# A change to a kernel

A Trainium2 kernel in Tile for eight cores. Each change is traced through the code before it is run; then its result is given, and at the end why.

## The inputs

From the reference program:

~~~python
D_MODEL = 2048
BATCH = 1
SEQ = 512
DEPTH = 1
D_MIX = D_MODEL
D_LRU = D_MIX // 2
D_RWKV = D_MIX - D_LRU
LRU_HEADS = 4
LRU_BLOCK = D_LRU // LRU_HEADS
LRU_CONV = 4
LRU_C = 8.0
RWKV_HEAD = 64
RWKV_HEADS = D_RWKV // RWKV_HEAD
LORA_W = 64
LORA_A = 64
LORA_V = 32
LORA_G = 160
N_SHIFT = 3 * D_RWKV + LORA_W + LORA_A + LORA_G
D_IN = 2 * D_LRU + N_SHIFT
D_FF = 3 * D_MODEL
FFN_CONV = 3
D_PLE = 256
RMS_EPS = 1e-6
LNX_EPS = 64e-5
kernel_name = 'hybrid_rglru_rwkv7_parallel_heads'
~~~

The reference program's inputs, by name, type and shape, before any split over the cores:

~~~text
x: bfloat16 [1, 512, 2048]
p: bfloat16 [1, 1, 512, 256]
ln_mix: bfloat16 [1, 2048]
w_in: bfloat16 [1, 2048, 5408]
w_in_vres: bfloat16 [0, 2048, 32]
mu_shift: bfloat16 [1, 3360]
mu_shift_vres: bfloat16 [0, 32]
conv_a_w: bfloat16 [1, 4, 1024]
conv_a_b: bfloat16 [1, 1024]
lru_wx: bfloat16 [1, 4, 256, 256]
lru_bx: bfloat16 [1, 1024]
lru_wa: bfloat16 [1, 4, 256, 256]
lru_ba: bfloat16 [1, 1024]
lru_lambda: bfloat16 [1, 1024]
lru_norm: bfloat16 [1, 1024]
rwkv_w0: bfloat16 [1, 1024]
rwkv_w2: bfloat16 [1, 64, 1024]
rwkv_a0: bfloat16 [1, 1024]
rwkv_a2: bfloat16 [1, 64, 1024]
rwkv_v0: bfloat16 [0, 1024]
rwkv_v2: bfloat16 [0, 32, 1024]
rwkv_g2: bfloat16 [1, 160, 1024]
rwkv_kk: bfloat16 [1, 1024]
rwkv_ka: bfloat16 [1, 1024]
rwkv_rk: bfloat16 [1, 16, 64]
rwkv_lnx_w: bfloat16 [1, 1024]
rwkv_lnx_b: bfloat16 [1, 1024]
w_o: bfloat16 [1, 2048, 2048]
ln_ffn: bfloat16 [1, 2048]
w_gate: bfloat16 [1, 2048, 6144]
w_up: bfloat16 [1, 2048, 6144]
conv_f_w: bfloat16 [1, 3, 6144]
conv_f_b: bfloat16 [1, 6144]
w_down: bfloat16 [1, 6144, 2048]
ln_ple: bfloat16 [1, 2048]
w_ple_gate: bfloat16 [1, 2048, 2048]
w_ple_proj: bfloat16 [1, 256, 2048]
ln_ple_post: bfloat16 [1, 2048]
ln_final: bfloat16 [2048]
~~~

## The kernel

This version passes the check below. Parts that the changes do not touch are left out, as marked.

~~~python
from contextlib import ExitStack
import concourse.bass as bass
from concourse import mybir
F32 = mybir.dt.float32
F32R = mybir.dt.float32r
F16 = mybir.dt.float16
BF = mybir.dt.bfloat16
I32 = mybir.dt.int32
ALU = mybir.AluOpType
ACT = mybir.ActivationFunctionType
X = mybir.AxisListType.X
ALL8 = ("core_a", "core_b", "hbm")
GROUPS = [list(range(8))]
S = 512
TN = 256
NH = S // TN
NJ = TN // 128
C = 64
SA = 2.0 ** -3
SB = 2.0 ** -4
SF = 2.0 ** -5
SP = 2.0 ** -10
EM = 0.6065306597126334
def input_shard_spec():
    v = (None, ALL8)
    spec = {k: v for k in ("lru_lambda", "lru_norm", "lru_bx", "lru_ba", "rwkv_w0", "rwkv_a0", "rwkv_kk",
                           "rwkv_ka", "rwkv_lnx_w", "rwkv_lnx_b", "ln_ffn", "ln_ple", "ln_ple_post", "conv_f_b")}
    spec["ln_final"] = (ALL8,)
    spec["rwkv_rk"] = (None, ALL8, None)
    for k in ("rwkv_w2", "rwkv_a2", "rwkv_g2", "w_o", "w_gate", "w_up", "w_down", "w_ple_gate", "w_ple_proj", "conv_f_w"):
        spec[k] = (None, None, ALL8)
    spec["lru_wx"] = (None, ("core_a", "core_b"), None, "hbm")
    spec["lru_wa"] = (None, ("core_a", "core_b"), None, "hbm")
    return spec
def kernel(tc, ins, outs):
    nc = tc.nc
    out = outs[0]
    V, A, G, PE = nc.vector, nc.scalar, nc.gpsimd, nc.tensor
    def act(o, i, f, **kw):
        return A.activation(o, i, f, **kw)
    def tt(o, a, b, op, eng=None):
        return (eng or V).tensor_tensor(out=o, in0=a, in1=b, op=op)
    def ts(o, a, s1, s2, op0, op1, eng=None):
        return (eng or V).tensor_scalar(out=o, in0=a, scalar1=s1, scalar2=s2, op0=op0, op1=op1)
    def stt(o, a, s, b, op0, op1):
        return V.scalar_tensor_tensor(out=o, in0=a, scalar=s, in1=b, op0=op0, op1=op1)
    MUL, ADD, SUB, MAX, POW = ALU.mult, ALU.add, ALU.subtract, ALU.max, ALU.pow
    with tc.sbuf_pool(name="cst", bufs=1) as cst, tc.sbuf_pool(name="wts", bufs=1) as wts, \
            tc.sbuf_pool(name="hb", bufs=1) as hb, tc.sbuf_pool(name="sml", bufs=2) as sml, \
            tc.psum_pool(name="pz0", bufs=1) as pz0, tc.psum_pool(name="pz1", bufs=1) as pz1, tc.psum_pool(name="pwk0", bufs=2) as pwk0, \
            tc.psum_pool(name="pwk1", bufs=2) as pwk1, tc.psum_pool(name="psm0", bufs=1) as psm0, \
            tc.psum_pool(name="psm1", bufs=1) as psm1, ExitStack() as es:
        pwk, psm, pz = (pwk0, pwk1), (psm0, psm1), (pz0, pz1)
        half = [0]
        nmm = [0]
        def ps_mm():
            nmm[0] += 1
            if nmm[0] % 2:
                return pz[nmm[0] // 2 % 2].tile([128, 2, TN], F32, name="mm")
            return pwk[half[0]].tile([128, 2, TN], F32, name="wk")
        def ps_z():
            return pz[half[0]].tile([128, 2, TN], F32, name="mm")
        def ps_wk(shape=(128, 512), dt=F32):
            return pwk[half[0]].tile(list(shape), dt, name="wk")
        def ps_sm(shape, dt=F32):
            return psm[half[0]].tile(shape, dt, name="sm")
        tmo = es.enter_context(tc.sbuf_pool(name="tmo", bufs=1))
        stage1 = ExitStack()
        wt1 = stage1.enter_context(tc.sbuf_pool(name="wt1", bufs=1))
        lrp = stage1.enter_context(tc.sbuf_pool(name="lrp", bufs=1))
        tm0x = ExitStack()
        tm0 = tm0x.enter_context(tc.sbuf_pool(name="tm0", bufs=1, side="right"))
        tm1x = ExitStack()
        tm1 = tm1x.enter_context(tc.sbuf_pool(name="tm1", bufs=1))
        xpool = ExitStack()
        big = xpool.enter_context(tc.sbuf_pool(name="xpool", bufs=1))
        spid = nc.sync.partition_id()
        warm = cst.tile([1, 2], F32, name="warm")
        V.memset(warm[:], 0.0)
        act(warm[:, 0:1], warm[:, 1:2], ACT.Exp)
        idf = cst.tile([128, 128], F32, name="idf")
        G.memset(idf[:], 1.0)
        G.affine_select(out=idf[:], in_=idf[:], pattern=[[-1, 128]], compare_op=ALU.is_equal, fill=0.0, base=0, channel_multiplier=1)
        idb = cst.tile([128, 128], BF, name="idb")
        V.tensor_copy(idb[:], idf[:])
        win = ins["w_in"][0].rearrange("(k p) n -> p k n", p=128)
        tab = cst.tile([1, 8], F32, name="tab")
        V.memset(tab[:], 1.0)
        V.memset(tab[:, 0:1], 0.0)
        pmask = cst.tile([65, 1], F32, name="pmask")
        V.memset(pmask[:], 1.0)
        xo65 = wt1.tile([128, 2048], BF, name="xp")[0:65, :]
        nc.sync.dma_start(xo65[1:65, :], ins["x"][0, bass.ds(spid * 64, 64), :])
        nc.sync.dma_start(xo65[0:1, :], ins["x"][0, bass.ds(((spid + 7) % 8) * 64 + 63, 1), :])
        nc.sync.dma_start(pmask[0:1, 0:1], tab[0:1, bass.ds(spid, 1)])
        rowA = cst.tile([32, 128], BF, name="rowA")
        V.memset(rowA[:], 0.0)
        nc.scalar.dma_start(rowA[0:16, :], ins["ln_mix"][0, :].rearrange("(k p) -> k p", p=128))
        nc.scalar.dma_start(rowA[16:18, :], ins["mu_shift"][0, 3072:3328].rearrange("(a n) -> a n", a=2))
        nc.scalar.dma_start(rowA[18:19, 0:32], ins["mu_shift"][0:1, 3328:3360])
        rowB = cst.tile([32, 128], BF, name="rowB")
        rowC = cst.tile([32, 128], BF, name="rowC")
        V.memset(rowB[:], 0.0)
        nrow = [0]
        col = {}
        def addrows(name, n, ap, row, eng):
            r = nrow[0]
            eng.dma_start(row[r % 32:r % 32 + n, 0:ap.shape[-1]], ap)
            col[name] = r
            nrow[0] += n
        names = ("mu_rkv", "mu_l0", "mu_l2", "cw0", "cw1", "cb0", "cb1")
        for nm, n in zip(names, (3, 2, 1, 4, 4, 1, 1)):
            col[nm] = nrow[0]
            nrow[0] += n
        for i, nm in enumerate(("rwkv_w0", "rwkv_a0", "rwkv_kk", "rwkv_ka", "lru_bx", "lru_ba", "lru_lambda", "lru_norm")):
            addrows(nm, 1, ins[nm][:, :], rowB, nc.scalar if i % 2 else G)
        addrows("rk", 1, ins["rwkv_rk"][:, :, :].rearrange("a h n -> a (h n)"), rowB, nc.scalar)
        addrows("lnx_w", 1, ins["rwkv_lnx_w"][:, :], rowB, G)
        addrows("lnx_b", 1, ins["rwkv_lnx_b"][:, :], rowB, nc.scalar)
        gpid = nc.gpsimd.partition_id()
        gown = gpid * 128
# ... lines 122 to 132 left out
        w_l = wt1.tile([128, 16, 384], BF, name="w3")[:, :, 0:288]
        w_z = {}
        zoff = {"k": sown + 3072, "r": sown + 2048, "v": sown + 4096, "xo": sown, "xn": soth, "y": sown + 1024}
        for nm in ("k", "r", "v"):
            w_z[nm] = wt1.tile([128, 16, 128], BF, name="w_" + nm)[:]
        w2 = wts.tile([128, 128], BF, name="w2")
        g2 = wts.tile([128, 2, 128], BF, name="g2")
        lwx = wts.tile([128, 2, 128], BF, name="lwx")
        lwa = wts.tile([128, 2, 128], BF, name="lwa")
        sbit = (spid % 2) * 128
        nbit = (1 - (spid % 2)) * 128
        def gate(dst, src):
            V.tensor_copy(dst, src)
        def load_z(nm):
            nc.sync.dma_start(w_z[nm], win[:, :, bass.ds(zoff[nm], 128)])
        def load_w(stage, src=None):
            if stage == 0:
                nc.sync.dma_start(w_l, win[:, :, 5120:5408])
                load_z("k")
            elif stage == 1:
                gate(w_z["r"][0:1, 0, 0:1], src)
                load_z("r")
                gate(w_z["v"][0:1, 0, 0:1], src)
                gate(w2[0:1, 0:1], src)
                nc.sync.dma_start(w2[0:64, :], ins["rwkv_w2"][0])
                nc.sync.dma_start(w2[64:128, :], ins["rwkv_a2"][0])
                nc.sync.dma_start(g2[:, 0, :], ins["rwkv_g2"][0, 0:128, :])
                nc.sync.dma_start(g2[0:32, 1, :], ins["rwkv_g2"][0, 128:160, :])
                load_z("v")
            else:
                w3 = wt1.tile([128, 16, 384], BF, name="w3")
                for i, nm in enumerate(("xo", "xn", "y")):
                    w_z[nm] = w3[:, :, i * 128:(i + 1) * 128]
                gate(w_z["xo"][0:1, 0, 0:1], src)
                gate(w_z["xn"][0:1, 0, 0:1], src)
                gate(w_z["y"][0:1, 0, 0:1], src)
                gate(lwx[0:1, 0, 0:1], src)
                load_z("xo")
                load_z("xn")
                for t, nm in ((lwx, "lru_wx"), (lwa, "lru_wa")):
                    nc.sync.dma_start(t[:, 0, :], ins[nm][0, 0, bass.ds(sbit, 128), :])
                    nc.sync.dma_start(t[:, 1, :], ins[nm][0, 0, bass.ds(nbit, 128), :])
                load_z("y")
        load_w(0)
        idr = cst.tile([128, 128], F32R, name="idr")
        V.tensor_copy(idr[:], idf[:])
        id64 = cst.tile([128, 64], F32, name="id64")
        tt(id64[:], idf[:, 0:64], idf[:, 64:128], ADD)
        id16 = cst.tile([128, 128], F16, name="id16")
        V.tensor_copy(id16[:], idf[:])
        up = cst.tile([128, 128], F16, name="up")
        G.memset(up[:], 1.0)
        G.affine_select(out=up[:], in_=up[:], pattern=[[1, 128]], compare_op=ALU.is_gt, fill=0.0, base=0, channel_multiplier=-1)
        def block_mask(b):
            n = 128 // b
            t = cst.tile([128, 128], F16, name=f"bm{b}")
            G.memset(t[:], 1.0)
            v3 = t[:].rearrange("p (n b) -> p n b", b=b)
            G.affine_select(out=v3, in_=v3, pattern=[[-b, n], [0, b]], compare_op=ALU.is_ge, fill=0.0, base=0, channel_multiplier=1)
            G.affine_select(out=v3, in_=v3, pattern=[[b, n], [0, b]], compare_op=ALU.is_ge, fill=0.0, base=b - 1, channel_multiplier=-1)
            return t
        bm16, bm64 = block_mask(16), block_mask(64)
        gm = cst.tile([128, 4, 128], F16, name="gm")
        tt(gm[:, 0, :], up[:], bm64[:], MUL)
        tt(gm[:, 2, :], up[:], bm64[:], MUL)
        V.tensor_copy(gm[:, 1, :], gm[:, 0, :])
        tt(gm[:, 1, :], gm[:, 0, :], id16[:], ADD)
        V.tensor_copy(gm[:, 3, :], gm[:, 1, :])
        off16 = cst.tile([128, 128], F16, name="off16")
        tt(off16[:], bm64[:], bm16[:], SUB)
        bdf = cst.tile([128, 128], F32R, name="bdf")
        V.tensor_copy(bdf[:], bm64[:])
        ones = cst.tile([128, 128], F32, name="ones")
        V.memset(ones[:], 1.0)
        oneb = cst.tile([128, 1], BF, name="oneb")
        V.memset(oneb[:], 1.0)
        smask = cst.tile([128, TN], F32, name="smask")
        V.memset(smask[:], 1.0)
        V.memset(smask[:].rearrange("p (n c) -> p n c", c=C)[:, :, 0:1], 0.0)
        pA = ps_sm([128, 32], BF)
        PE.transpose(pA[:], rowA[:], idb[0:32, 0:32])
        gmix = cst.tile([128, 32], F32, name="gmix")
        V.tensor_copy(gmix[:], pA[:])
        omul = cst.tile([128, 3], F32, name="omul")
        ts(omul[:], gmix[:, 16:19], -1.0, 1.0, MUL, ADD)
        pc = cst.tile([128, 64], F32, name="pc")
        def P(name, i=0):
            r = col[name] + i
            return pc[:, r:r + 1]
        phalf = cst.tile([128, 2], F32, name="phalf")
        V.memset(phalf[:, 0:1], 0.5)
        V.memset(phalf[:, 1:2], -0.5)
        def pwr(o, a, i):
            sh = list(a.shape)
            e = phalf[0:sh[0], i:i + 1]
            for _ in sh[2:]:
                e = e.unsqueeze(1)
            return G.tensor_tensor(out=o, in0=a, in1=e.to_broadcast(sh), op=POW)
        def gather(name, dst, src, pattern):
            with tc.collective(replica_groups=GROUPS, shared_outs=[dst], sems=1) as cc:
                inc = cc.remote_dma_broadcast_einops(dst, src, remote_sem=cc.sems[0], repeat=pattern)
                cc.wait_inc(cc.sems[0], inc, acquire=[dst])
        def gather2(dst, src, sdst, ssrc):
            with tc.collective(replica_groups=GROUPS, shared_outs=[dst, sdst], sems=2) as cc:
                i2 = cc.remote_dma_broadcast_einops(sdst, ssrc, remote_sem=cc.sems[1], repeat="R p f -> S (R p) f")
                i1 = cc.remote_dma_broadcast_einops(dst, src, remote_sem=cc.sems[0], repeat="R p f -> S p R f")
                cc.wait_inc(cc.sems[1], i2, acquire=[sdst])
                cc.wait_inc(cc.sems[0], i1, acquire=[dst])
        ss65 = cst.tile([65, 1], F32, name="ss65")
        rs65 = cst.tile([128, 1], F32, name="rs65")
        v65 = cst.tile([128, 1], F32, name="v65")
        V.memset(v65[:], 1.0)
        j65 = tm1.tile([128, 4, 4, 128], F16, name="gmat")[:].rearrange("p a b n -> p (a b n)")
        ss65b = cst.tile([65, 1], F32, name="ss65b")
        act(j65[0:65, 0:1152], xo65[:, 0:1152], ACT.Square, accum_out=ss65[:])
        V.scalar_tensor_tensor(out=j65[0:65, 1152:2048], in0=xo65[:, 1152:2048], scalar=1.0, in1=xo65[:, 1152:2048],
                               op0=MUL, op1=MUL, accum_out=ss65b[:])
# ... lines 250 to 253 left out
        dg65 = cst.tile([65, 65], F16, name="dg65")
        ts(dg65[:], idf[0:65, 0:65], rs65[0:65, :], None, MUL, ALU.bypass)
        uTo = big.tile([128, 65, 16], F16, name="uTo")
        for kb, kn in ((0, 7), (7, 7), (14, 2)):
            p = ps_mm()
            p3 = p[:].rearrange("p a n -> p (a n)")[:, 0:kn * 65].rearrange("p (k n) -> p k n", k=kn)
            for k in range(kn):
                PE.matmul(p3[:, k, :], lhsT=xo65[:, (kb + k) * 128:(kb + k + 1) * 128], rhs=dg65[:], start=True, stop=True)
            tt(uTo[:].rearrange("p n k -> p k n")[:, kb:kb + kn, :], p3, gmix[:, kb:kb + kn].unsqueeze(2).to_broadcast([128, kn, 65]), MUL)
        uT = wt1.tile([128, 8, 64, 16], F16, name="uT")
        lz = wt1.tile([128, 8, 192], F16, name="lz")
        uTv, uTs = uT[:].rearrange("p r n k -> p r (n k)"), uTo[:, 1:65, :].rearrange("p n k -> p (n k)")
        with tc.collective(replica_groups=GROUPS, shared_outs=[uTv, lz[:]], sems=2) as cc:
            i1 = cc.remote_dma_broadcast_einops(uTv, uTs, remote_sem=cc.sems[0], repeat="R p f -> S p R f")
            lsrc = big.tile([128, 3, 64], F16, name="lsrc")
            V.memset(lsrc[:], 0.0)
            lsh = big.tile([128, 3, 64], F32, name="lsh")
# ... lines 271 to 275 left out
            for i, m in ((0, 128), (1, 128), (2, 32)):
                mui = gmix[0:m, 16 + i:17 + i]
                l = lsh[0:m, i, :]
                act(l, p3[0:m, i, 1:65], ACT.Copy, scale=omul[0:m, i:i + 1])
                stt(l, p3[0:m, i, 0:64], mui, l, MUL, ADD)
                if i == 0:
                    act(lsrc[0:64, 0, :], l[0:64, :], ACT.Tanh)
                    V.tensor_copy(lsrc[64:128, 0, :], l[64:128, :])
                else:
                    act(l, l, ACT.Tanh, scale=0.5)
                    ts(lsrc[0:m, i, :], l, 0.5, 0.5, MUL, ADD)
            i2 = cc.remote_dma_broadcast_einops(lz[:], lsrc[:].rearrange("p a n -> p (a n)"), remote_sem=cc.sems[1], repeat="R p f -> S p R f")
            cc.wait_inc(cc.sems[0], i1, acquire=[uTv])
            cc.wait_inc(cc.sems[1], i2, acquire=[lz[:]])
        load_w(1, lsrc[0:1, 2, 0:1])
        load_w(2, lz[0:1, 0, 0:1])
        pB = ps_sm([128, 32], BF)
        PE.transpose(pB[:], rowB[:], idb[0:32, 0:32])
        V.tensor_copy(pc[:, 0:32], pB[:])
        dcw = wt1.tile([128, 8, 128], BF, name="dcw")
        for i in range(8):
            ts(dcw[:, i, :], idb[:], P(f"cw{i // 4}", i % 4), None, MUL, ALU.bypass)
        NDER = [0]
        der = cst.tile([128, 32], F32, name="der")
        def D(n=1):
            r = NDER[0]
            NDER[0] += n
            return der[:, r:r + n]
        mu_all = pc[:, col["mu_rkv"]:col["mu_rkv"] + 6]
        omu = D(6)
        ts(omu, mu_all, -1.0, 1.0, MUL, ADD)
        hbx, hba, hw0, ha0 = D(), D(), D(), D()
        for o, nm in ((hbx, "lru_bx"), (hba, "lru_ba"), (hw0, "rwkv_w0"), (ha0, "rwkv_a0")):
            ts(o, P(nm), 0.5, None, MUL, ALU.bypass)
        oka = D()
        ts(oka, P("rwkv_ka"), -0.5, 1.0, MUL, ADD)
# ... lines 312 to 334 left out
        xp = wt1.tile([128, 2048], BF, name="xp")
        xown, pin = (xp[:, i * 1024:(i + 1) * 1024].rearrange("p (t n) -> p t n", t=4) for i in range(2))
        gate(xown[0:1, 0, 0:1], lz[0:1, 0, 0:1])
        gate(pin[0:1, 0, 0:1], lz[0:1, 0, 0:1])
        gate(rowC[0:1, 0:1], lz[0:1, 0, 0:1])
        nc.sync.dma_start(xown, ins["x"][0].rearrange("(t p) n -> p t n", p=128)[:, :, bass.ds(spid * 256, 256)])
        nc.sync.dma_start(pin, ins["p"][0, 0].rearrange("(t p) n -> p t n", p=128))
        w_o = wts.tile([128, 16, 256], BF, name="w_o")
        gate(w_o[0:1, 0, 0:1], lz[0:1, 0, 0:1])
        nc.sync.dma_start(w_o[:], ins["w_o"][0].rearrange("(k p) n -> p k n", p=128))
        for nm in ("ln_ffn", "ln_ple", "ln_ple_post"):
            addrows(nm, 2, ins[nm][0, :].rearrange("(k p) -> k p", p=128), rowC, nc.sync)
        addrows("ln_final", 2, ins["ln_final"][:].rearrange("(k p) -> k p", p=128), rowC, nc.sync)
        addrows("cfw", 18, ins["conv_f_w"][0, :, :].rearrange("j (m p) -> (j m) p", p=128), rowC, nc.sync)
        addrows("cfb", 6, ins["conv_f_b"][0, :].rearrange("(m p) -> m p", p=128), rowC, nc.sync)
        zlast = hb.tile([128, 6], F32, name="zlast")
        xprev = hb.tile([128, 2, 3], F16, name="xprev")
        hlast = hb.tile([128, 1], F32, name="hlast")
        V.memset(hlast[:], 0.0)
        gprev = hb.tile([128, 6, 2], F32, name="gprev")
        V.memset(gprev[:], 0.0)
        s16 = [hb.tile([128, 64], F16, name=f"s16_{i}") for i in range(S // C + 1)]
        V.memset(s16[0][:], 0.0)
        xT = hb.tile([128, 2, S], BF, name="xT")
        h1 = hb.tile([128, 2, S], F32, name="h1")
        def stat_row(sqs, nm):
            p = ps_sm([1, TN])
            for i, q in enumerate(sqs):
                PE.matmul(p[:], lhsT=oneb[:], rhs=q, start=i == 0, stop=i == len(sqs) - 1)
            return p
        def bcast_rstd(st8, div, eps, scale, nm):
            p = ps_sm([128, NJ])
            for j in range(NJ):
                PE.matmul(p[:, j:j + 1], lhsT=st8[:, j * 128:(j + 1) * 128], rhs=ones[0:8, 0:1], start=True, stop=True)
            v = sml.tile([128, NJ], F32, name=f"bv{half[0]}")
            ts(v[:], p[:], 1.0 / div, eps, MUL, ADD)
            r = sml.tile([128, NJ], F32, name=f"br{half[0]}")
            pwr(r[:], v[:], 1)
            if scale != 1.0:
                ts(r[:], r[:], scale, None, MUL, ALU.bypass)
            return bcast_cols(r, nm)
        def bcast_cols(r, nm):
            rx = cur[0].tile([128, NJ, 128], F32R, name="rx")
            V.tensor_copy(rx[:], r[:].unsqueeze(2).to_broadcast([128, NJ, 128]))
            p = ps_sm([128, TN])
            for j in range(NJ):
                PE.matmul(p[:, j * 128:(j + 1) * 128], lhsT=rx[:, j, :], rhs=idr[:], start=True, stop=True)
            o = cur[0].tile([128, TN], F32, name="rb", bufs=3)
            A.copy(o[:], p[:])
            return o
        cur = [None]
        zpp = [None]
        def zproj(w, hf, first):
            if first:
                zpp[0] = ps_z()
            o = ps_wk()[:, 0:TN] if first is None else zpp[0][:, 0 if first else 1, :]
            for k in range(16):
                PE.matmul(o.rearrange("p (r n) -> p r n", r=4), lhsT=w[:, k, :], rhs=uT[:, 4 * hf:4 * hf + 4, :, k],
                          start=k == 0, stop=k == 15)
            return o
        def shifted(i, p, hf, o, m=128):
            a = hf * TN
            mui = pc[0:m, col["mu_rkv"] + i:col["mu_rkv"] + i + 1]
            t = TS()
            act(t[0:m, :], p, ACT.Copy, scale=omu[0:m, i:i + 1])
            stt(o[:, 1:TN], p[:, 0:TN - 1], mui, t[0:m, 1:TN], MUL, ADD)
            if hf == 0:
                V.tensor_copy(o[:, 0:1], t[0:m, 0:1])
                V.tensor_copy(zlast[0:m, i:i + 1], p[:, TN - 1:TN])
            else:
                stt(o[:, 0:1], zlast[0:m, i:i + 1], mui, t[0:m, 0:1], MUL, ADD)
        def T32(nm):
            return cur[0].tile([128, TN], F32, name=nm)
        def TL():
            return lrp.tile([128, TN], F32, name="ringl", bufs=6)
        def TS():
            return cur[0].tile([128, TN], F32, name="ring", bufs=5)
        def mixer(hf):
            a = hf * TN
            tmp = cur[0]
            half[0] = hf
            kz, rz, vz = T32("kz"), T32("rz"), T32("vz")
            zk = zproj(w_z["k"], hf, None)
            zr = zproj(w_z["r"], hf, True)
            shifted(1, zk, hf, kz[:])
            kkr = TS()
# ... lines 421 to 427 left out
            rk = sml.tile([128, NJ, 2], F32, name="rkk")
            ssk = sml.tile([128, NJ, 2], F32, name="ssk")
# ... lines 430 to 456 left out
            L = TS()
# ... lines 458 to 460 left out
            E = tmp.tile([128, nchunk, C + 1], F32, name="Ep")
# ... lines 462 to 464 left out
            idE = tmp.tile([128, nchunk, 64], F32, name="idE")
            tt(idE[:], id64[:].unsqueeze(1).to_broadcast([128, nchunk, 64]), E[:, :, C:C + 1].to_broadcast([128, nchunk, 64]), MUL, G)
            mt16 = tmp.tile([128, nchunk, 128], F16, name="mt16")
# ... lines 468 to 477 left out
            rkb = tmp.tile([128, TN], F16, name="rkb")
# ... lines 479 to 483 left out
            aq = tmp.tile([128, NJ, 2, 128], F32R, name="aq")
# ... lines 485 to 488 left out
            bt = tmp.tile([128, TN], F32R, name="bt")
            kt = tmp.tile([128, TN], F32R, name="kt")
# ... lines 491 to 495 left out
            ch = tmp.tile([128, 4, TN], F16, name="ch")
# ... lines 497 to 504 left out
            tok = tmp.tile([128, 4, NJ, 128], F16, name="tok")
            A.copy(tok[:], ptk[:])
            btok, ktok, atok, vtok = (tok[:, i] for i in range(4))
            NB = NJ * 2
            gmat = tmp.tile([128, NB, 4, 128], F16, name="gmat")
# ... lines 510 to 518 left out
            am = tmp.tile([128, NB, 128], F16, name="am")
# ... lines 520 to 524 left out
            def W4(nm):
                return tmp.tile([128, NB, 128], F16, name="w4", bufs=8)
# ... lines 527 to 532 left out
            def mm4(l, r):
                p = ps_wk()
                for q in range(NB):
                    PE.matmul(p[:, q * 128:(q + 1) * 128], lhsT=l[:, q, :], rhs=r[:, q, :], start=True, stop=True)
                return p[:].rearrange("p (q n) -> p q n", q=NB)
            def cp(p):
                o = W4("cp")
                A.copy(o[:], p)
                return o
            def addto(p, x):
                o = W4("ad")
                tt(o[:], p, x[:], ADD)
                return o
# ... lines 546 to 556 left out
            rt = tmp.tile([128, NB, 2, 64], F16, name="rt")
# ... lines 558 to 567 left out
            wu = tmp.tile([128, NJ, 2, 128], F16, name="wu")
            tt(wu[:].rearrange("p j w (h n) -> p j h w n", h=2), p.rearrange("p (j h) (w n) -> p j h w n", j=NJ, w=2),
               x1[:].rearrange("p (j h) (w n) -> p j h w n", j=NJ, w=2), ADD)
            qh = tmp.tile([128, TN], F16, name="rkb")[:].rearrange("p (j n) -> p j n", j=NJ)
# ... lines 572 to 587 left out
            nn = tmp.tile([128, NJ, 2, 64], F32, name="nn")
# ... lines 589 to 611 left out
            yn = tmp.tile([128, NJ, 2, 64], F16, name="yn")
            mv = sml.tile([128, NJ, 2, 2], F32, name="mv")
            for j in range(NJ):
                for h in range(2):
                    bs = sml.tile([128, 6], F32, name="bs")
                    V.bn_stats(out=bs[:], in_=py[h][:, j, :])
                    V.bn_aggr(out=mv[:, j, h, :], in_=bs[:])
            rv = sml.tile([128, NJ * 2], F32, name="rv")
# ... lines 620 to 630 left out
            pay = tmp.tile([128, 2, TN], F16, name="pay1")
            tt(pay[:, 1, :], yt[:], gg[:], MUL)
            zx = lrp.tile([128, 2, 3 + TN], F16, name="zx")
# ... lines 634 to 641 left out
            yz = lrp.tile([128, TN], F32, name="yz")
# ... lines 643 to 645 left out
            xb16 = lrp.tile([128, 2, TN], F16, name="xb16")
# ... lines 647 to 690 left out
            sqb = lrp.tile([128, TN], BF, name="sqb")
# ... lines 692 to 694 left out
            st = lrp.tile([1, TN], F32, name="stm")
            A.copy(st[:], p[:])
            return pay, st
        def mixer_send(hf, pay, st):
            dst = (hb if hf == 0 else wgu[0]).tile([128, 8, 2 * TN], F16, name=f"gA{hf}")
            sd = hb.tile([8, TN], F32, name=f"sA{hf}")
            gather2(dst[:], pay[:].rearrange("p a n -> p (a n)"), sd[:], st[:])
            return dst, sd
        def outproj(hf, mg, ms):
# ... lines 704 to 709 left out
            u = tmp.tile([128, 2, TN], F16, name="ft", bufs=nft)
            for m in range(2):
# ... lines 712 to 722 left out
                sqb = tmp.tile([128, TN], BF, name="sqb", bufs=2)
                act(sqb[:], hh, ACT.Square)
                sqs.append(sqb)
            p = stat_row([q[:] for q in sqs], "ffn")
            st = tmp.tile([1, TN], F32, name="st", bufs=1)
            A.copy(st[:], p[:])
            dst = (wgu if hf == 0 else late)[0].tile([128, 8, 2 * TN], F16, name=f"gB{hf}")
            sd = hb.tile([8, TN], F32, name=f"sA{hf}")
            gather2(dst[:], u[:].rearrange("p a n -> p (a n)"), sd[:], st[:])
            return dst, sd
        def ffn(hf, ug, us):
            a = hf * TN
            tmp = cur[0]
            half[0] = hf
            rb = bcast_rstd(us, 2048.0, 1e-6, 1.0 / SF, "rbF")
            ao = tmp.tile([128, 6, TN], F16, name="pay3")
            for m in range(6):
                p = pz[m % 2].tile([128, 2, TN], F32, name="mm")
                for i, w in ((0, wg[m // 4]), (1, wu_[m // 4])):
                    for R in range(8):
                        for j in range(2):
                            PE.matmul(p[:, i, :], lhsT=w[:, 2 * R + j, (m % 4) * 128:(m % 4 + 1) * 128], rhs=ug[:, R, j * TN:(j + 1) * TN],
                                      start=R + j == 0, stop=R + j == 8)
                gt = tmp.tile([128, 2 + TN], F32, name="gt")
# ... lines 747 to 749 left out
                V.tensor_copy(gprev[:, m, :], gt[:, TN:TN + 2])
                t = T32("cv")
                act(t[:], g0, ACT.Copy, scale=P("cfw", 12 + m))
                stt(t[:], gt[:, 1:1 + TN], P("cfw", 6 + m), t[:], MUL, ADD)
                stt(t[:], gt[:, 0:TN], P("cfw", m), t[:], MUL, ADD)
                act(t[:], t[:], ACT.Gelu_apprx_tanh, bias=P("cfb", m))
                uu = T32("uu")
                tt(uu[:], p[:, 1, :], rb[:], MUL)
                tt(ao[:, m, :], t[:], uu[:], MUL)
            if hf == 0:
                dst = late[0].tile([128, 8, 6 * TN], F16, name="actg0")
            else:
                dst = late[0].tile([128, 8, 6 * TN], F16, name="actg1")
            gather("act", dst[:], ao[:].rearrange("p a n -> p (a n)"), "R p f -> S p R f")
            return dst
        h2sq = {}
        def down(hf, ag):
            a = hf * TN
            tmp = cur[0]
            half[0] = hf
            u = tmp.tile([128, 2, TN], F16, name="ft", bufs=3)
            p = ps_wk((128, 2, TN))
            sqs = []
            for m in range(2):
                for R in range(8):
                    for j in range(6):
                        PE.matmul(p[:, m, :], lhsT=w_d(6 * R + j)[:, m * 128:(m + 1) * 128], rhs=ag[:, R, j * TN:(j + 1) * TN],
                                  start=R + j == 0, stop=(R == 7 and j == 5))
                hh = h1[:, m, a:a + TN]
                tt(hh, hh, p[:, m, :], ADD)
                ts(u[:, m, :], hh, gple[:, m:m + 1], None, MUL, ALU.bypass)
                sqb = tmp.tile([128, TN], BF, name="sqb", bufs=2)
                act(sqb[:], hh, ACT.Square)
                sqs.append(sqb)
            pr = stat_row([q[:] for q in sqs], "ple")
            st = tmp.tile([1, TN], F32, name="st", bufs=1)
            A.copy(st[:], pr[:])
            dst = (hb if hf == 0 else wgu[0]).tile([128, 8, 2 * TN], F16, name=f"gA{hf}")
            sd = late[0].tile([8, TN], F32, name=f"u4s{hf}")
            gather2(dst[:], u[:].rearrange("p a n -> p (a n)"), sd[:], st[:])
            return dst, sd
        def ple_proj():
            for m in range(2):
                for hf in range(NH):
                    p = pwk0.tile([128, 2, TN], F32, name="wk")
                    for k in range(2):
                        PE.matmul(p[:, 0, :], lhsT=w_pp[:, k, m * 128:(m + 1) * 128], rhs=pT[:, k, hf * TN:(hf + 1) * TN],
                                  start=k == 0, stop=k == 1)
                    act(pp[:, m, hf * TN:(hf + 1) * TN], p[:, 0, :], ACT.Copy, scale=0.5)
        def ple(hf, ug, us):
            a = hf * TN
            tmp = cur[0]
            half[0] = hf
            rb = bcast_rstd(us, 2048.0, 1e-6, 1.0 / SP, "rbP")
            eg = tmp.tile([128, 2, TN], F32, name="eg")
            qs = [[], [], []]
            p = ps_z()
            for m in range(2):
                for R in range(8):
                    for j in range(2):
                        PE.matmul(p[:, m, :], lhsT=w_pg[:, 2 * R + j, m * 128:(m + 1) * 128], rhs=ug[:, R, j * TN:(j + 1) * TN],
                                  start=R + j == 0, stop=R + j == 8)
                t = T32("tf")
                tt(t[:], p[:, m, :], rb[:], MUL)
                act(t[:], t[:], ACT.Tanh, scale=0.5)
                stt(t[:], t[:], 1.0, pp[:, m, a:a + TN], ADD, MUL)
                ts(eg[:, m, :], t[:], P("ln_ple_post", m), None, MUL, ALU.bypass)
                hh = h1[:, m, a:a + TN]
                for i in range(3):
                    q = tmp.tile([128, TN], BF, name=f"pq{i}", bufs=2)
                    if i == 0:
                        act(q[:], t[:], ACT.Square)
                    elif i == 1:
                        tt(q[:], hh, eg[:, m, :], MUL)
                    else:
                        act(q[:], eg[:, m, :], ACT.Square)
                    qs[i].append(q)
            st = tmp.tile([1, 3 * TN], F32, name="st3", bufs=1)
            for i in range(3):
                pr = stat_row([q[:] for q in qs[i]], "e")
                A.copy(st[:, i * TN:(i + 1) * TN], pr[:])
            sd = late[0].tile([8, 3 * TN], F32, name=f"es{hf}")
            gather("es", sd[:], st[:], "R p f -> S (R p) f")
            p4 = ps_sm([128, NJ, 4])
            for j in range(NJ):
                for i in range(4):
                    src = us[:, j * 128:(j + 1) * 128] if i == 3 else sd[:, i * TN + j * 128:i * TN + (j + 1) * 128]
                    PE.matmul(p4[:, j, i:i + 1], lhsT=src, rhs=ones[0:8, 0:1], start=True, stop=True)
            tq = sml.tile([128, NJ, 4], F32, name="tq")
            V.tensor_copy(tq[:], p4[:])
            v = sml.tile([128, NJ], F32, name="fv")
            r1 = sml.tile([128, NJ], F32, name="fr1")
            ts(v[:], tq[:, :, 0], 1.0 / 2048, 1e-6, MUL, ADD)
            pwr(r1[:], v[:], 1)
            w = sml.tile([128, NJ], F32, name="fw")
            tt(w[:], tq[:, :, 2], r1[:], MUL)
            stt(w[:], tq[:, :, 1], 2.0, w[:], MUL, ADD)
            tt(w[:], w[:], r1[:], MUL)
            tt(w[:], w[:], tq[:, :, 3], ADD)
            ts(w[:], w[:], 1.0 / 2048, 1e-6, MUL, ADD)
            r2 = sml.tile([128, NJ], F32, name="fr2")
            pwr(r2[:], w[:], 1)
            rb1 = bcast_cols(r1, "rb1")
            rb2 = bcast_cols(r2, "rb2")
            fo = tmp.tile([128, 2, TN], BF, name="ft", bufs=3)
            for m in range(2):
                t = T32("tf")
                tt(t[:], eg[:, m, :], rb1[:], MUL)
                tt(t[:], t[:], h1[:, m, a:a + TN], ADD)
                stt(fo[:, m, :], t[:], P("ln_final", m), rb2[:], MUL, MUL)
            pt = ps_wk((128, NJ, 2, 128), BF)
            for j in range(NJ):
                for m in range(2):
                    PE.transpose(pt[:, j, m, :], fo[:, m, j * 128:(j + 1) * 128], idb[:])
            ft = tmp.tile([128, NJ * 256], BF, name="ft", bufs=3)
            V.tensor_copy(ft[:], pt[:].rearrange("p j m n -> p (j m n)"))
            og = (wgu if hf == 0 else late)[0].tile([128, 8, NJ * 256], BF, name=f"gB{hf}")
            gather("o", og[:], ft[:], "R p f -> S p R f")
            for j in range(NJ):
                r0 = a + j * 128
                (nc.sync if j == 0 else nc.scalar).dma_start(
                    out[0, r0:r0 + 128, :].rearrange("p (r c) -> p r c", r=8), og[:, :, j * 256:(j + 1) * 256])
        late = [tmo]
        cur[0] = tm0
        mg = [mixer_send(0, *mixer(0))]
        pT = hb.tile([128, 2, S], BF, name="pT")
        for src, dst in ((xown, xT), (pin, pT)):
            p = pz0.tile([128, 2, S], BF, name="mm")
            for m in range(2):
                for j in range(4):
                    PE.transpose(p[:, m, j * 128:(j + 1) * 128], src[:, j, m * 128:(m + 1) * 128], idb[:])
            A.copy(dst[:], p[:])
        pC = pz0.tile([128, 32], BF, name="mm")
        PE.transpose(pC[:], rowC[:], idb[0:32, 0:32])
        V.tensor_copy(pc[:, 32:64], pC[:])
        ts(gffn, pc[:, col["ln_ffn"]:col["ln_ffn"] + 2], SF, None, MUL, ALU.bypass)
        ts(gple, pc[:, col["ln_ple"]:col["ln_ple"] + 2], SP, None, MUL, ALU.bypass)
        tm0x.close()
        wgup = es.enter_context(tc.sbuf_pool(name="wgu", bufs=1, side="right"))
        wgu = [wgup]
        wg = [wgup.tile([128, 16, 512], BF, name="w_g")]
        wu_ = [wgup.tile([128, 16, 512], BF, name="w_u")]
        def load_gu(dst, nm, c0, c1, nq):
            r = 16 // nq
            for q in range(nq):
                nc.sync.dma_start(dst[:, q * r:(q + 1) * r, :],
                                  ins[nm][0, q * r * 128:(q + 1) * r * 128, c0:c1].rearrange("(k p) n -> p k n", p=128))
        load_gu(wg[0], "w_gate", 0, 512, 2)
        load_gu(wu_[0], "w_up", 0, 512, 2)
        cur[0] = tm1
        m1 = mixer(1)
        cur[0] = tmo
        ug = [outproj(0, *mg[0])]
        mg.append(mixer_send(1, *m1))
        xpool.close()
        tm1x.close()
        stage1.close()
        with tc.sbuf_pool(name="late", bufs=1) as lt, tc.sbuf_pool(name="tmpl", bufs=2) as tl:
            cur[0], late[0] = tl, lt
            wg.append(lt.tile([128, 16, 256], BF, name="w_g2"))
            wu_.append(lt.tile([128, 16, 256], BF, name="w_u2"))
            load_gu(wg[1], "w_gate", 512, 768, 1)
            load_gu(wu_[1], "w_up", 512, 768, 1)
            pp = lt.tile([128, 2, S], F32, name="pp")
            w_pp = lt.tile([128, 2, 256], BF, name="w_pp")
            nc.sync.dma_start(w_pp[:], ins["w_ple_proj"][0].rearrange("(k p) n -> p k n", p=128))
            cur[0] = tl
            ug.append(outproj(1, *mg[1]))
            cur[0] = tmo
            w_pg = wts.tile([128, 16, 256], BF, name="w_o")
            nc.sync.dma_start(w_pg[:], ins["w_ple_gate"][0].rearrange("(k p) n -> p k n", p=128))
            ag = [ffn(0, *ug[0])]
            ple_proj()
            ag.append(ffn(1, *ug[1]))
            cur[0] = tl
            w_da = wgup.tile([128, 32, 256], BF, name="w_g")
            w_db = lt.tile([128, 16, 256], BF, name="w_g2")
            for t, k0, nk in ((w_da, 0, 16), (w_da, 16, 16), (w_db, 32, 16)):
                nc.sync.dma_start(t[:, k0 % 32:k0 % 32 + nk, :],
                                  ins["w_down"][0, k0 * 128:(k0 + nk) * 128, :].rearrange("(k p) n -> p k n", p=128))
            w_d = lambda k: w_da[:, k] if k < 32 else w_db[:, k - 32]
            vg = [down(hf, ag[hf]) for hf in range(NH)]
            for hf in range(NH):
                ple(hf, *vg[hf])
~~~

## The check

Each version is built for the chip and then run in the instruction-level simulator with its race detector on. The run must end, and the outputs must be finite and agree with the reference within bounds. A version can fail by a data race, a semaphore race, a deadlock, NaN or inf, wrong values, a read of memory that it has not written, or a refusal by the build. The simulator fills memory that was never written with NaN and refuses most reads of bytes that still belong to an earlier tile. Tile gives a tile its slot at its first write; tiles of one tag take their slots in the order in which the code first writes them, while other ready work may be reordered; a deadlock over slots is found when the kernel is built. The race detector takes semaphore waits and drains, with what follows from them, as order. Queue order serves between TensorE's matmuls and transposes, except in the row-tile case below; on another engine it does not order a compute instruction's write after an earlier compute instruction's read, whatever the distance. It also counts as data races, when nothing orders them, two engines on one PSUM bank and 32-partition quadrant, reads included; two matmuls from different row tiles of one tiling mode into one bank and quadrant; and two Pool instructions in which different Q7 cores both read or both write the same 16 partitions, the cores being counted from each operand's start partition. A wait on an engine's compute instruction covers its earlier compute instructions. Most reads of SBUF or PSUM bytes last written under another tensor's name are refused, padding included.

## Change 1, to the kernel above

~~~diff
--- before.py
+++ after.py
@@ -101,6 +101,7 @@
         rowB = cst.tile([32, 128], BF, name="rowB")
         rowC = cst.tile([32, 128], BF, name="rowC")
         V.memset(rowB[:], 0.0)
+        V.memset(rowC[:], 0.0)
         nrow = [0]
         col = {}
         def addrows(name, n, ap, row, eng):
@@ -204,6 +205,12 @@
         V.tensor_copy(bdf[:], bm64[:])
         ones = cst.tile([128, 128], F32, name="ones")
         V.memset(ones[:], 1.0)
+        sel3 = cst.tile([128, 3, 3], BF, name="sel3")
+        V.memset(sel3[:], 0.0)
+        for i in range(3):
+            V.memset(sel3[:, i, i:i + 1], 1.0)
+        sel24 = cst.tile([24, 3], F32, name="sel24")
+        V.tensor_reduce(out=sel24[:], in_=idf[0:24, 0:24].rearrange("p (r i) -> p i r", i=3), op=ADD, axis=X)
         oneb = cst.tile([128, 1], BF, name="oneb")
         V.memset(oneb[:], 1.0)
         smask = cst.tile([128, TN], F32, name="smask")
@@ -344,7 +351,8 @@
         nc.sync.dma_start(w_o[:], ins["w_o"][0].rearrange("(k p) n -> p k n", p=128))
         for nm in ("ln_ffn", "ln_ple", "ln_ple_post"):
             addrows(nm, 2, ins[nm][0, :].rearrange("(k p) -> k p", p=128), rowC, nc.sync)
-        addrows("ln_final", 2, ins["ln_final"][:].rearrange("(k p) -> k p", p=128), rowC, nc.sync)
+        lnf = cst.tile([128, 256], BF, name="lnf")
+        nc.sync.dma_start(lnf[:], ins["ln_final"][:].unsqueeze(0).to_broadcast([128, 256]))
         addrows("cfw", 18, ins["conv_f_w"][0, :, :].rearrange("j (m p) -> (j m) p", p=128), rowC, nc.sync)
         addrows("cfb", 6, ins["conv_f_b"][0, :].rearrange("(m p) -> m p", p=128), rowC, nc.sync)
         zlast = hb.tile([128, 6], F32, name="zlast")
@@ -796,12 +804,12 @@
                         PE.matmul(p[:, 0, :], lhsT=w_pp[:, k, m * 128:(m + 1) * 128], rhs=pT[:, k, hf * TN:(hf + 1) * TN],
                                   start=k == 0, stop=k == 1)
                     act(pp[:, m, hf * TN:(hf + 1) * TN], p[:, 0, :], ACT.Copy, scale=0.5)
-        def ple(hf, ug, us):
+        def ple_a(hf, ug, us):
             a = hf * TN
             tmp = cur[0]
             half[0] = hf
             rb = bcast_rstd(us, 2048.0, 1e-6, 1.0 / SP, "rbP")
-            eg = tmp.tile([128, 2, TN], F32, name="eg")
+            eg = tmp.tile([128, 2, TN], F32, name="eg", bufs=2)
             qs = [[], [], []]
             p = ps_z()
             for m in range(2):
@@ -824,17 +832,38 @@
                     else:
                         act(q[:], eg[:, m, :], ACT.Square)
                     qs[i].append(q)
-            st = tmp.tile([1, 3 * TN], F32, name="st3", bufs=1)
-            for i in range(3):
-                pr = stat_row([q[:] for q in qs[i]], "e")
-                A.copy(st[:, i * TN:(i + 1) * TN], pr[:])
-            sd = late[0].tile([8, 3 * TN], F32, name=f"es{hf}")
-            gather("es", sd[:], st[:], "R p f -> S (R p) f")
+            pr = ps_sm([3, TN])
+            for m in range(2):
+                for i in range(3):
+                    PE.matmul(pr[:], lhsT=sel3[:, i, :], rhs=qs[i][m][:], start=m + i == 0, stop=m == 1 and i == 2)
+            st = tmp.tile([3, TN], F32, name="st3", bufs=2)
+            A.copy(st[:], pr[:])
+            return st, eg
+        def ple_t(hf, eg, eh):
+            a = hf * TN
+            half[0] = hf
+            egt, hgt = [], []
+            for j in range(NJ):
+                for lst, src, nm in ((egt, lambda m: eg[:, m, j * 128:(j + 1) * 128], "egt"),
+                                     (hgt, lambda m: h1[:, m, a + j * 128:a + (j + 1) * 128], "hgt")):
+                    p = ps_wk((128, 256))
+                    for m in range(2):
+                        PE.transpose(p[:, m * 128:(m + 1) * 128], src(m), idf[:])
+                    t = eh[:, hf * 4 + j * 2 + (nm == "hgt"), :]
+                    A.copy(t, p[:])
+                    lst.append(t)
+            return egt, hgt
+        def ple_b(hf, sd, us, egt, hgt):
+            a = hf * TN
+            tmp = cur[0]
+            half[0] = hf
             p4 = ps_sm([128, NJ, 4])
             for j in range(NJ):
-                for i in range(4):
-                    src = us[:, j * 128:(j + 1) * 128] if i == 3 else sd[:, i * TN + j * 128:i * TN + (j + 1) * 128]
-                    PE.matmul(p4[:, j, i:i + 1], lhsT=src, rhs=ones[0:8, 0:1], start=True, stop=True)
+                js = slice(j * 128, (j + 1) * 128)
+                PE.matmul(p4[:, j, 3:4], lhsT=us[:, js], rhs=ones[0:8, 0:1], start=True, stop=True)
+            for j in range(NJ):
+                js = slice(j * 128, (j + 1) * 128)
+                PE.matmul(p4[:, j, 0:3], lhsT=sd[:, js], rhs=sel24[:], start=True, stop=True)
             tq = sml.tile([128, NJ, 4], F32, name="tq")
             V.tensor_copy(tq[:], p4[:])
             v = sml.tile([128, NJ], F32, name="fv")
@@ -849,26 +878,14 @@
             ts(w[:], w[:], 1.0 / 2048, 1e-6, MUL, ADD)
             r2 = sml.tile([128, NJ], F32, name="fr2")
             pwr(r2[:], w[:], 1)
-            rb1 = bcast_cols(r1, "rb1")
-            rb2 = bcast_cols(r2, "rb2")
-            fo = tmp.tile([128, 2, TN], BF, name="ft", bufs=3)
-            for m in range(2):
-                t = T32("tf")
-                tt(t[:], eg[:, m, :], rb1[:], MUL)
-                tt(t[:], t[:], h1[:, m, a:a + TN], ADD)
-                stt(fo[:, m, :], t[:], P("ln_final", m), rb2[:], MUL, MUL)
-            pt = ps_wk((128, NJ, 2, 128), BF)
-            for j in range(NJ):
-                for m in range(2):
-                    PE.transpose(pt[:, j, m, :], fo[:, m, j * 128:(j + 1) * 128], idb[:])
-            ft = tmp.tile([128, NJ * 256], BF, name="ft", bufs=3)
-            V.tensor_copy(ft[:], pt[:].rearrange("p j m n -> p (j m n)"))
-            og = (wgu if hf == 0 else late)[0].tile([128, 8, NJ * 256], BF, name=f"gB{hf}")
-            gather("o", og[:], ft[:], "R p f -> S p R f")
-            for j in range(NJ):
-                r0 = a + j * 128
-                (nc.sync if j == 0 else nc.scalar).dma_start(
-                    out[0, r0:r0 + 128, :].rearrange("p (r c) -> p r c", r=8), og[:, :, j * 256:(j + 1) * 256])
+            fts = []
+            for j in range(NJ):
+                t = egt[j]
+                stt(t, t, r1[:, j:j + 1], hgt[j], MUL, ADD)
+                ft = tmp.tile([128, 256], BF, name="fo", bufs=2 * NJ)
+                stt(ft[:], t, r2[:, j:j + 1], lnf[:], MUL, MUL)
+                fts.append(ft)
+            return fts
         late = [tmo]
         cur[0] = tm0
         mg = [mixer_send(0, *mixer(0))]
@@ -894,8 +911,11 @@
             for q in range(nq):
                 nc.sync.dma_start(dst[:, q * r:(q + 1) * r, :],
                                   ins[nm][0, q * r * 128:(q + 1) * r * 128, c0:c1].rearrange("(k p) n -> p k n", p=128))
-        load_gu(wg[0], "w_gate", 0, 512, 2)
-        load_gu(wu_[0], "w_up", 0, 512, 2)
+        for t in (wg[0], wu_[0]):
+            G.tensor_copy(t[0:1, 0, 0:1], mg[0][0][0:1, 0, 0:1])
+        for c in range(2):
+            for t, nm in ((wg[0], "w_gate"), (wu_[0], "w_up")):
+                nc.sync.dma_start(t[:, :, c * 256:(c + 1) * 256], ins[nm][0, :, c * 256:(c + 1) * 256].rearrange("(k p) n -> p k n", p=128))
         cur[0] = tm1
         m1 = mixer(1)
         cur[0] = tmo
@@ -929,5 +949,31 @@
                                   ins["w_down"][0, k0 * 128:(k0 + nk) * 128, :].rearrange("(k p) n -> p k n", p=128))
             w_d = lambda k: w_da[:, k] if k < 32 else w_db[:, k - 32]
             vg = [down(hf, ag[hf]) for hf in range(NH)]
+            eh = wgup.tile([128, 16, 256], F32, name="w_u")
+            sd = [lt.tile([24, TN], F32, name=f"es{hf}") for hf in range(NH)]
+            og = [(wgup if hf == 0 else lt).tile([128, NJ, 8, 256], BF, name=f"gB{hf}") for hf in range(NH)]
+            outs_ = [t[:] for t in sd] + [og[hf][:, j] for hf in range(NH) for j in range(NJ)]
+            pa, pt = [], []
+            with tc.collective(replica_groups=GROUPS, shared_outs=outs_, sems=len(outs_)) as cc:
+                inc = []
+                for hf in range(NH):
+                    pa.append(ple_a(hf, *vg[hf]))
+                    inc.append(cc.remote_dma_broadcast_einops(sd[hf][:], pa[hf][0][:], remote_sem=cc.sems[hf], repeat="R p f -> S (R p) f"))
+                for hf in range(NH):
+                    pt.append(ple_t(hf, pa[hf][1], eh))
+                for hf in range(NH):
+                    cc.wait_inc(cc.sems[hf], inc[hf], acquire=[sd[hf][:]])
+                for hf in range(NH):
+                    fts = ple_b(hf, sd[hf], vg[hf][1], *pt[hf])
+                    for j in range(NJ):
+                        q = NH + hf * NJ + j
+                        inc.append(cc.remote_dma_broadcast_einops(og[hf][:, j], fts[j][:], remote_sem=cc.sems[q], repeat="R p f -> S p R f"))
+                for hf in range(NH):
+                    for j in range(NJ):
+                        q = NH + hf * NJ + j
+                        cc.wait_inc(cc.sems[q], inc[q], acquire=[og[hf][:, j]])
             for hf in range(NH):
-                ple(hf, *vg[hf])
+                for j in range(NJ):
+                    r0 = hf * TN + j * 128
+                    (nc.sync if j == 0 else nc.scalar).dma_start(
+                        out[0, r0:r0 + 128, :].rearrange("p (r c) -> p r c", r=8), og[hf][:, j])
~~~

### Trace

1. Hunks in order.
 - `rowC` gets a memset.
 - `sel3` (BF, 18 bytes) and `sel24` (F32, 12 bytes) are added in `cst`.
 - The `ln_final` rows leave `rowC`; `lnf` (BF, 512 bytes a partition) is loaded by a broadcast DMA.
 - `ple` is split into `ple_a`, `ple_t` and `ple_b`. Statistics go from three `[1, TN]` rows to one `[3, TN]` tile. Column broadcasts give way to F32 transposes into `eh`. Output tiles use tag `fo`.
 - The first 512 columns of `w_gate`/`w_up` are gated by two Pool copies and loaded by column halves.
 - The tail becomes one collective with six shared outputs and six semaphores, using tags `w_u`, `es0/1` and `gB0/1`.

2. Do the `rowC` indices still hold? The old rows were 2+2+2+2+18+6 = 32, filling `pc[:, 32:64]` exactly, so `nrow` has to be 32 when they start (part of that count is in left-out lines). Now 30 rows are used: ln_ffn 32, ln_ple 34, ln_ple_post 36, cfw 38..55, cfb 56..61. `P("cfw", 12 + m)` reads `col`, so it follows the move. Rows 30 and 31 of `rowC` are no longer loaded, yet `PE.transpose(pC[:], rowC[:], ...)` reads them. `V.memset(rowC[:], 0.0)` writes them. The printed users of `P("ln_final", m)` are gone.

3. `sel24`: the view `"p (r i) -> p i r"` of `idf[0:24, 0:24]` is [24, 3, 8]; the reduction over r gives 1 where p % 3 == i. Row 0 has i=0, row 4 has i=1, row 23 has i=2. F32 in and out, so no low-precision accumulation. `sel3[:, i, :]` is the unit row i.

4. `lnf`: `ln_final` is sharded 2048/8 = 256, and the destination is [128, 256]. The old load went through the sync queue into a BF tile, and HWDGE does not cast, so the source is BF here too. The repeated element is on the source side only, which the Trainium skill's DMA page permits.

5. `ple_a` accumulation. Out is `pr` [3, 256] F32, 1024 bytes, one bank. Order: m=0,i=0 with start; m=0,i=1; m=0,i=2; m=1,i=0; m=1,i=1; m=1,i=2 with stop. All six share K=128 and one output, so a single start suffices. Row i receives q_i for both m, and the other rows gain 0. The `pq{i}` tags hold 2 slots; hf=1's first `pq0` waits for hf=0's matmul, which depends on nothing in hf=1. No cycle.

6. Liveness across the halves. `st3` has 2 slots and two tiles; `eg` has 2 slots and both stay alive to `ple_t`. `rb` is used once a half. `sm` is taken by bcast_rstd, bcast_cols, `pr`, then `p4`, each evacuated before the next. `psm0` and `psm1` are separate. That closes the slot question.

7. Statistics send: source [3, 256], pattern `"R p f -> S (R p) f"`, destination [24, 256]. Core R lands at rows 3R..3R+2; core 7 at 21..23. `PE.matmul(p4[:, j, 0:3], lhsT=sd[:, js], rhs=sel24[:])` sums row 3R+i over R into column i. This matches `tq[:, :, 0]`, 1 and 2; column 3 comes from `us`. Each start clears bits and not data, and no column is accumulated later, so columns survive. K=8 and K=24 both start at partition 0 and fit one 32-row strip, so there are not two row tiles in that bank. `V.tensor_copy(tq[:], p4[:])` reads eight written columns.

8. `ple_t`: are the operands legal and placed right? `src(m)` is F32 [128, 128], `idf` is F32 and `p` is F32 PSUM of 1024 bytes; a transpose writes the input dtype, so the types agree. The lambdas are called inside their own j trip. Slots in `eh`: hf=0 gives 0,1,2,3; hf=1 gives 4,5,6,7, all below 16. `eh` is 16*256*4 = 16384 bytes, and the old `w_u` was 16*512*2 = 16384. Its first write, `A.copy(t, p[:])`, takes the slot after ffn's last read of `wu_[0]`. Only copied slices are read afterwards.

9. `ple_b` arithmetic: `stt(t, t, r1[:, j:j + 1], hgt[j], MUL, ADD)` is eg*r1 + h1 with tokens on partitions, and r1 has the token of block j on partitions too. The next one multiplies by r2 and `lnf`, whose free index is m*128+p; the two transposes put channel m*128+c in that column. Same value as before. Both SBUF inputs start in quadrant 0. In-place use reads and writes the same elements. `fo` has 4 slots for 2+2 tiles, so all four sends can be outstanding.

10. Output gather: og is [128, 2, 8, 256] BF = 8192 bytes; the old `gB0/1` were 8*512*2 = 8192, in the same pools (`wgup`, `lt`). Each `og[hf][:, j]` is [128, 8, 256]; core R writes block R, and slices are disjoint. Former contents were last read in `ffn(0)` and `ffn(1)`, and naming og in `shared_outs` puts the peers' writes behind the collective's ready handshake. `es` falls from 3072 to 1024 bytes each, and `gA` tiles still hold `vg`.

11. Semaphores: sd uses 0 and 1; q = 2 + 2*hf + j gives 2, 3, 4, 5. `inc` is appended in that same order, so `inc[q]` matches `cc.sems[q]`. Each semaphore takes one broadcast, so no wait can be met by another's increments. Could cores block each other? Both statistics sends precede both sd waits on every core, and the og sends depend only on sd and local work; og waits follow. No cycle. The final DMAs read after `acquire=[og[hf][:, j]]`.

12. Weight gate: `G.tensor_copy(t[0:1, 0, 0:1], mg[0][0][0:1, 0, 0:1])` reads gA0 in SBUF, acquired in `gather2`, legal for Pool. Both copies start at partition 0, hence the same core. The c=0 DMA overlaps the gate byte and is ordered behind it. c=1 covers columns 256..511; together they fill the 512 columns ffn(m<4) uses, and 768 shard columns exist. It does not wait on later local work: gA0 depends only on every core's mixer(0).

13. Space: `tl` gains `fo` 2048 and loses 1024 in `st3`; `lt` loses 4096. `cst` gains around 600 bytes, which also counts in stage 1, where left-out tiles prevent a total.

14. Weighing: no fault appears in the printed lines. The riskiest new access is the peers' writes into `og`, slices of reused `gB` slots inside a collective that also holds compute; `shared_outs=outs_` and the per-slice `acquire` close it. Residual risks are the small `cst` growth and the builder's handling of six shared outputs. The forecast is a pass.

Verdict before the run: it passes the check (chance of passing: 79 in 100).

### Result

The version passed the check.

## Why change 1 passed

A near version produced NaN or inf:

~~~text
concourse.bass_interp.WorkerFailure: Worker process crashed during simulation: 1 (exit code 1), 2 (exit code 1), 3 (exit code 1), 4 (exit code 1), 5 (exit code 1), 6 (exit code 1), 7 (exit code 1), 8 (exit code 1)
Worker 1 raised bass_rust.NonfiniteError: mm_976 has 256 nan elements, 6.25%
(The other workers' errors are in this exception's `raised`, and on stderr.)
~~~

From that version to this one (the hunks that bear on the fault; 6 others are left out):

~~~diff
--- before.py
+++ after.py
@@ -102,4 +102,5 @@
         rowC = cst.tile([32, 128], BF, name="rowC")
         V.memset(rowB[:], 0.0)
+        V.memset(rowC[:], 0.0)
         nrow = [0]
         col = {}
~~~

The place most easily broken is `rowC`. The change takes `ln_final` out of it, so `addrows` now writes 2+2+2+18+6 = 30 rows, while `PE.transpose(pC[:], rowC[:], idb[0:32, 0:32])` still reads 32. `V.memset(rowC[:], 0.0)` gives rows 30 and 31 a value.

The near version differs here by that memset alone. Its message names an `mm` tile with 256 NaN elements, 6.25%. `pC` carries that tag and is [128, 32], or 4096 elements. Two unwritten rows become two columns of 128, which is 256, and 256/4096 is 6.25%. The message does not name the instruction, but the count fits this transpose exactly. In the kernel before the change, the two `ln_final` rows made 32 and covered the tile, so no memset was needed.

The deciding rule comes from the check and the message: memory never written holds NaN, and a non-finite PSUM result stops the run when it is read, as `V.tensor_copy(pc[:, 32:64], pC[:])` reads all of `pC` here, even though the printed code reads no `pc` column from those rows. The near version stopped there, so its simulation says nothing about instructions that had not executed by then; its six other differing hunks are not printed, so what they change cannot be told here. What stale bytes in those rows would do on a chip was not run.

The trace in hindsight. Step 2 decided it: it found that "Rows 30 and 31 of `rowC` are no longer loaded" although the transpose reads them, and closed this with the memset. The recounts hold: 30 rows, `eh` 16384 bytes, `og` 8192, `fo` plus 2048 against `st3` minus 1024, `lt` minus 4096. Step 14 names `og` as the riskiest access; the near version's run points to `rowC` instead. Step 2's start at row 32 rests partly on left-out lines, step 4's source dtype is inferred, and step 13 could form no `cst` total. The pass settles the doubts about space and the six shared outputs for the build and simulator only.

To carry over. When rows are removed from a packed tile that is still transposed whole, recount the rows written against the rows read, and find the line that writes the remainder, even if no later code uses those columns.
